# A change to a kernel

A Trainium2 kernel in raw Bass. Each change is traced through the code before it is run; then its result is given, and at the end why.

## The inputs

From the reference program:

~~~python
D_MODEL = 1024
BATCH = 1
SEQ = 256
DEPTH = 2
N_MIXERS = 2
N_CONV = (DEPTH + 1) // 2
N_ATTN = DEPTH // 2
CONV_WIDTH = 31
N_HEADS = 8
HEAD_DIM = D_MODEL // (2 * N_HEADS)
V_DIM = 2 * HEAD_DIM
Q_BLOCK = 128
NUM_BUCKETS = 32
MAX_EXACT = NUM_BUCKETS // 2
MAX_DISTANCE = 128
D_FF = int(math.ceil(8 * D_MODEL / 3 / 256) * 256)
PLE_DIM = 256
EPS = 1e-6
DEPTH_2 = 1
CHUNK = 64
SGU_BLOCK = 128
D_A = 1024
A_GROUPS = 8
A_GROUP_DIM = D_A // A_GROUPS
D_B = 1024
POOL_WINDOWS = (2, 4, 8, 16)
B_GROUPS = len(POOL_WINDOWS)
B_GROUP_DIM = D_B // B_GROUPS
D_C = 1024
CONV_WIDTH_2 = 3
N_BRANCH = 3
SPLIT_SIZES = (D_A, D_A, D_A, D_B, D_B, D_C, D_C, D_C, D_C, N_BRANCH * D_MODEL)
N_IN = sum(SPLIT_SIZES)
SPLIT_OFFSETS = tuple(int(o) for o in np.cumsum(SPLIT_SIZES)[:-1])
RMS_EPS = 1e-6
LN_EPS = 1e-5
_drawn_inputs = setup_inputs
def setup_inputs(seed=0):
    out = dict(first_inputs(seed))
    for name, value in second_inputs(seed + 1).items():
        if name != "x":
            out[name + "_2"] = value
    return out
def setup_inputs(seed=0):
    import zlib
    import numpy as np
    out = dict(_drawn_inputs(seed))
    spreads = {}
    factors = {'conv_b_pw1': 3.064,
     'conv_ln_b': 3.394,
     'attn_q_norm_g': 2.681,
     'attn_k_norm_g': 2.743,
     'attn_lambda_k2': 4.135,
     'ple_norm_g': 5.14,
     'sgu_ln_g_2': 8.0,
     'sgu_ln_b_2': 48.807,
     'sgu_b_2': 8.0,
     'pool_b_2': 8.0,
     'pool_scale_2': 3.62,
     'conv_b_2': 50.073,
     'attn_lambda_k1': 2.856}
    for name, (base, spread) in spreads.items():
        noise = np.random.default_rng([zlib.crc32(name.encode()), seed]).standard_normal(out[name].shape)
        drawn = base * np.exp(spread * noise) if base else spread * noise
        out[name] = __import__('jax').numpy.asarray(drawn.astype(out[name].dtype))
    for name, factor in factors.items():
        out[name] = (out[name] * factor).astype(out[name].dtype)
    return out
~~~

## The kernel

This version passes the check below. Parts that the changes do not touch are left out, as marked.

~~~python
import math
from contextlib import ExitStack
import numpy as np
import concourse.bass as bass
from concourse import mybir
F32 = mybir.dt.float32
F32R = mybir.dt.float32r
I32 = mybir.dt.int32
ALU = mybir.AluOpType
ACT = mybir.ActivationFunctionType
AX = mybir.AxisListType.X
P = 128
SEQ, D = 256, 1024
TT = SEQ // P
# ... lines 15 to 21 left out
EPS = 1e-6
# ... lines 23 to 54 left out
def build(nc, ws, x_tok, p_feat, par, rows, lam_rows, rel, onehot, sgu_w, pool_m, toep, u_scr, out):
    ctx = ExitStack()
    with ctx:
# ... lines 58 to 70 left out
        ident = sb("ident", [P, P])
        ones = sb("ones", [P, P])
        st = sb("st", [P, 96])
        st2 = sb("st2", [P, 64])
# ... lines 75 to 106 left out
        wide = view(10992, 3, SEQ)
        y_sum = wide[:, 0, :]
# ... lines 109 to 155 left out
        pe_filled = sem("pe_filled")
# ... lines 157 to 159 left out
        def S(name):
            if name not in ev:
                ev[name] = sem(name)
            return ev[name]
# ... lines 164 to 175 left out
        def _(sp):
# ... lines 177 to 190 left out
        def _(pe):
# ... lines 192 to 240 left out
            def transpose_job(key, src, wait, gain):
# ... lines 242 to 245 left out
                for k in range(4):
                    ins = pe.transpose(banks[b][:, k * P:(k + 1) * P], src[:, k * P:(k + 1) * P], ident[:, :])
# ... lines 248 to 289 left out
            def ffn(layer, m):
                g0 = G[f"ffn{layer}"]
                def hidden_job(i):
# ... lines 293 to 295 left out
                    for t in range(TT):
                        pe.wait_ge(S("hidden"), 2 * (GU * layer + i) + t + 1)
                        for k in range(2):
                            ins = pe.transpose(banks[b][:, k * SEQ + t * P:k * SEQ + (t + 1) * P],
                                               hid[:, t, k * P:(k + 1) * P], ident[:, :])
# ... lines 301 to 339 left out
            def keep_warm(times, b):
                begin(b)
                for _ in range(times):
                    pe.transpose(banks[b][:, 0:P], ident[:, :], ident[:, :])
            def keep_busy(times, b):
                begin(b)
                for _ in range(times):
                    pe.matmul(banks[b][:, 0:P], ones[:, :], ident[:, :], start=True, stop=True)
# ... lines 348 to 351 left out
            end("bias", 4, pe.matmul(banks[4][0:HEADS, 0:384], rel_t[:, :], onehot_t[:, :], start=True, stop=True))
# ... lines 353 to 398 left out
            end("var", 7, ins, release=(S("y_r"), 1))
# ... lines 400 to 423 left out
            def weights(hd):
                def go():
# ... lines 426 to 429 left out
                    for k in range(3):
                        ins = pe.transpose(banks[b][:, k * P:(k + 1) * P], wt[:, hd % 2, k * P:(k + 1) * P], ident[:, :])
# ... lines 432 to 484 left out
            for t in range(TT):
                ins = pe.matmul(banks[4][:, t * P:(t + 1) * P], ones[:, :], diag[:, t, :], start=True, stop=True)
# ... lines 487 to 525 left out
                w = f // 2
                dst = banks[b][:, (f % 2) * SEQ:(f % 2 + 1) * SEQ]
                fs = slice(f * P, (f + 1) * P)
                pe.matmul(dst, av[:, 0, fs], pm[:, w, 0:SEQ], start=True, stop=False)
                ins = pe.matmul(dst[:, P:SEQ], av[:, 1, fs], pm[:, w, SEQ:384], start=False, stop=True)
                if f % 2:
                    end(("pool", w), b, ins)
            token_chunk(("bz", 1), G["bz"] + 2, x_hi, x_lo)
            g = G["poolw"]
            lo_ready(pe, g)
            for w in range(4):
                pe.wait_ge(*filled[("pool", w)][3])
            for n in range(2):
                for t in range(TT):
                    b = 4 * n + t
                    begin(b)
                    for w in (2 * n, 2 * n + 1):
                        for k in range(2):
                            c = slice((2 * w + k) * 256, (2 * w + k + 1) * 256)
                            ins = mm3(banks[b][:, (w % 2) * 256:(w % 2 + 1) * 256], tok(z_hi, 2 * w + k, t),
                                      tok(z_lo, 2 * w + k, t), w_hi[:, g % SPLIT, c], w_lo[:, g % SPLIT, c],
                                      k == 0, k == 1)
                    end(("pooled", n, t), b, ins, g if n == 1 and t == 1 else None)
            token_chunk(("gb", 0), G["gb"], x_hi, x_lo)
            token_chunk(("gb", 1), G["gb"] + 2, x_hi, x_lo, between=y_jobs("yb", au, 0))
            for n in range(2):
                token_chunk(("wb", n), G["wb"] + 2 * n, z_hi, z_lo, ready=job_ready("yb") if n == 0 else None,
                            hooks={(0, 0): [y_jobs("yb", au, 1)]} if n == 0 else {})
            for j in range(KB):
                for a in range(2):
                    feature_piece(("cc", j, a), G["cc"] + 2 * j + a, 4 + (2 * j + a) % 4,
                                  (S("c_zr"), j + 1) if a else None)
            for n in range(2):
                token_chunk(("gc", n), G["gc"] + 2 * n, x_hi, x_lo)
            def c_ready(a):
                pe.wait_ge(S("yc_split"), 4 * a + 4)
            token_chunk(("wc", 0), G["wc"], z_hi, z_lo, ready=c_ready)
            token_chunk(("wc", 1), G["wc"] + 2, z_hi, z_lo, between=y_jobs("merged", merged, 0))
            for n in range(2):
                token_chunk(("wout", n), G["wout"] + 2 * n, x_hi, x_lo, ready=job_ready("merged") if n == 0 else None,
                            hooks={(0, 0): [y_jobs("merged", merged, 1)]} if n == 0 else {},
                            release=h_release(6, n))
        def take(eng, key):
            s, v, b, _ = filled[key]
            eng.wait_ge(s, v)
            return banks[b], bank_free[b]
        def freed(eng, key):
            eng.wait_ge(*filled[key][3])
        @block.gpsimd
        def _(pool):
            n = [0]
            def link(ins):
                n[0] += 1
                ins.then_inc(pool_step, 1)
                pool.wait_ge(pool_step, n[0])
            link(pool.memset(ident[:, :], 0.0))
            pool.affine_select(out=ident[:, :], in_=ident[:, :], compare_op=ALU.not_equal, fill=1.0, base=0,
                               pattern=[[-1, P]], channel_multiplier=1).then_inc(S("consts"), 1)
            pool.memset(ones[:, :], 1.0).then_inc(S("consts"), 1)
# ... lines 585 to 590 stand in the diff
            pool.dma_start(lam_t[:, :, :], bass.AP(lam_rows.tensor, 0, [[0, P], [HD, 4], [1, HD]])).then_inc(S("ld_lam"), 16)
            pool.wait_ge(S("x_ss"), 2)
            link(pool.tensor_scalar(st2[:, 60:62], st[:, 80:82], 1.0 / D, EPS, ALU.mult, ALU.add))
            pool.tensor_tensor(st2[:, 48:50], st2[:, 60:62], st2[:, 56:58], ALU.pow).then_inc(S("x_r"), 1)
            def build_taps(i):
                at = PCOL["dw_q"] + ROUNDS * QUADS * i
                pool.tensor_tensor(taps_of[:, i, :, :, :].rearrange("p q j c -> p (q j) c"),
                                   lanes.unsqueeze(1).to_broadcast([P, ROUNDS * QUADS, LANE]),
                                   prm[:, at:at + ROUNDS * QUADS].unsqueeze(2).to_broadcast([P, ROUNDS * QUADS, LANE]),
                                   ALU.mult).then_inc(S("taps_built"), 1)
            def low(g):
                pool.wait_ge(hi_done, g + 1)
                pool.tensor_tensor(w_lo[:, g % SPLIT, :], raw[:, g % RAW, :], w_hi[:, g % SPLIT, :].bitcast(F32),
                                   ALU.subtract).then_inc(S("lo_pool"), 1)
            pool.wait_ge(S("ld_par"), 16)
            pool.wait_ge(S("lanes"), 1)
            build_taps(0)
            low(2)
            low(3)
            build_taps(1)
            low(4)
            build_taps(2)
            low(5)
            build_taps(3)
            for g in range(6, 11):
                low(g)
            pool.dma_start(row_b2, bcast(rows, 0)).then_inc(S("ld_b2"), 16)
            pool.wait_ge(S("bias_row"), 2)
            pool.dma_start(toep, bias_row[:, :].unsqueeze(1).to_broadcast([HEADS, P, 384])).then_inc(S("toep_out"), 16)
            pool.wait_ge(S("ld_b2"), 16)
            pool.wait_ge(S("v_split"), 4)
            for n_ in range(2):
                for t in range(TT):
                    c = slice(n_ * 512, (n_ + 1) * 512)
                    pool.tensor_tensor(h[:, t, c], h[:, t, c], row_b2[:, c], ALU.add).then_inc(S("h_biased"), 1)
            pool.wait_ge(S("h_done"), 4)
            pool.wait_ge(S("toep_out"), 16)
            pool.dma_start(toep_t[:, :, 0:SEQ], bass.AP(toep.tensor, P - 1, [[383, P], [P * 384, HEADS], [1, SEQ]])) \
                .then_inc(S("ld_toep"), 16)
            pool.dma_start(toep_t[:, :, SEQ:384], bass.AP(toep.tensor, 2 * P - 1, [[383, P], [P * 384, HEADS], [1, P]])) \
                .then_inc(S("ld_toep"), 16)
            pool.wait_ge(S("h_done"), 16)
            pool.dma_start(ln_row, bcast(rows, 1, 2)).then_inc(S("ld_sgu"), 16)
            pool.dma_start(sgu_t, sgu_w).then_inc(S("ld_sgu"), 16)
            pool.wait_ge(S("ld_sgu"), 32)
            pool.memset(sgu_t[HD:P, :, 0:HD], 0.0).then_inc(S("sgu_masked"), 1)
            pool.wait_ge(S("h_done"), 24)
            pool.dma_start(pm, pool_m).then_inc(S("ld_pm"), 16)
            pool.wait_ge(S("sgu_ready"), 2)
            pool.dma_start(pool_row, bcast(rows, 3, 2)).then_inc(S("ld_pool"), 16)
            for t in range(TT):
                for q in range(2):
                    freed(pool, ("mixed", t, q))
            pool.dma_start(final_row, bcast(rows, 5)).then_inc(S("ld_final"), 16)
            for t in range(TT):
                pool.wait_ge(S("h_ss"), 27 + t)
                link(pool.tensor_tensor(st[:, 8 + t:9 + t], st[:, t:t + 1], st[:, 2 + t:3 + t], ALU.add))
                link(pool.tensor_scalar(st2[:, 58 + t:59 + t], st[:, 8 + t:9 + t], 1.0 / D, EPS, ALU.mult, ALU.add))
                pool.tensor_tensor(st2[:, 12 + t:13 + t], st2[:, 58 + t:59 + t], st2[:, 56:57], ALU.pow).then_inc(S("out_r"), 1)
        @block.scalar
        def _(act):
            fed = [0]
            def feed(to):
                while fed[0] <= min(to, NPIECE - 1):
                    g = fed[0]
                    act.wait_ge(raw_loaded[g % RAW], 16 * (g // RAW + 1))
                    if g >= SPLIT:
                        act.wait_ge(w_used, g - SPLIT + 1)
                    act.activation(w_hi[:, g % SPLIT, :], raw[:, g % RAW, :], ACT.Copy).then_inc(hi_done, 1)
                    fed[0] += 1
            def ahead(g):
                feed(g + SPLIT - 1)
            tables = [0]
# ... lines 664 to 670 stand in the diff
                act.activation(dst[:, k0:k0 + 4, w], src, ACT.Copy).then_inc(S("t_hi"), 1)
            def h_split(m, n):
                for t in range(TT):
                    split_hi((m, n, t), x_hi, 4 * n, slice(t * P, (t + 1) * P))
            def h_stats(m, n):
                for t in range(TT):
                    act.wait_ge(S("h_done"), 4 * m + 2 * n + t + 1)
                    if 4 * m + 2 * n >= 2:
                        act.wait_ge(S("h_ss"), 4 * m + 2 * n + t - 1)
                    act.activation((junk if m < 6 else junk_f)[:, t * 512:(t + 1) * 512], h[:, t, n * 512:(n + 1) * 512],
                                   ACT.Square, accum_out=st[:, 4 * (m % 2) + 2 * n + t:4 * (m % 2) + 2 * n + t + 1]) \
                       .then_inc(S("h_ss"), 1)
            def plain_hi(key, dst, k0, w):
                bank, _ = take(act, ("tr",) + key)
                src = bank[:, :].rearrange("p (k c) -> p k c", k=4)
                act.activation(dst[:, k0:k0 + 4, w], src, ACT.Copy).then_inc(S("t_hi"), 1)
            def ffn(layer, m):
                g0 = G[f"ffn{layer}"]
                def hidden_hi(i):
                    bank, _ = take(act, ("tr", "hid", layer, i))
                    k0 = (2 * i) % KB
                    act.activation(z_hi[:, k0:k0 + 2, :], bank[:, :].rearrange("p (k s) -> p k s", k=2),
                                   ACT.Copy).then_inc(S("t_hi"), 1)
                for i in range(GU):
                    g = g0 + gu_at(i)
                    ahead(g)
                    if i:
                        hidden_hi(i - 1)
                        ahead(g + 1)
                    else:
                        act.wait_ge(S("r_done"), m + 1)
                    for t in range(TT):
                        bank, _ = take(act, (("gu", layer, i), t))
                        if i:
                            act.wait_ge(S("hidden"), 2 * (GU * layer + i - 1) + t + 1)
                        act.activation(silu_t[:, t, :], bank[:, 0:256], ACT.Silu,
                                       scale=st2[:, 2 * m + t:2 * m + t + 1]).then_inc(S("silu"), 1)
                        if i == 0 and t == 0:
                            ahead(g + 1)
                    if i >= 2 and i % 2 == 0:
                        ahead(g0 + down_at(i // 2 - 1))
                        ahead(g0 + down_at(i // 2 - 1) + 1)
                hidden_hi(GU - 1)
                ahead(g0 + 32)
                h_split(m + 1, 0)
                h_stats(m + 1, 0)
                h_stats(m + 1, 1)
                table(ACT.Sigmoid)
                h_split(m + 1, 1)
            gates = [0]
            def ple(layer, m):
                g0 = G[f"ple{layer}"]
                for n in range(2):
                    ahead(g0 + 2 * n)
                    if n:
                        h_split(m + 1, 0)
                        h_stats(m + 1, 0)
                    ahead(g0 + 2 * n + 1)
                    for t in range(TT):
# ... lines 730 to 734 left out
                        act.activation(gate_t[:, t, :], bank[:, :], ACT.Sigmoid,
                                       scale=st2[:, 2 * m + t:2 * m + t + 1]).then_inc(free, 1)
# ... lines 737 to 747 left out
            for t in range(TT):
                act.wait_ge(S(f"ld_h{t}"), 16)
                act.activation(sq_x[:, t, :], h[:, t, :], ACT.Square, accum_out=st[:, 80 + t:81 + t]) \
                   .then_inc(S("x_ss"), 1)
            act.wait_ge(S("ld_par"), 16)
            act.wait_ge(S("x_r"), 1)
            act.activation(x_s[:, 0, :], h[:, 0, :], ACT.Copy, scale=st2[:, 48:49]).then_inc(S("x_scaled"), 1)
            act.dma_start(p_t0, p_feat[0]).then_inc(S("ld_p0"), 16)
            act.dma_start(p_t1[:, :, :], p_feat[1]).then_inc(S("ld_p1"), 16)
            feed(0)
            h_split("x", 0)
            h_split("x", 1)
            feed(2)
            def sigmoid(f):
                q = PW_AT[f]
                bank, _ = take(act, ("pw1", f))
                if q >= 2:
                    act.wait_ge(S("u"), q - 1)
                act.activation(sig[:, q % 2, :], bank[:, SEQ:2 * SEQ], ACT.Sigmoid, bias=col("b_g", f)).then_inc(S("sig"), 1)
            def conv_out(f):
                bank, _ = take(act, ("conv", f))
                act.activation(y[:, f, :], bank[:, 0:SEQ], ACT.Identity, bias=col("dw_b", f)).then_inc(S("conv_pe"), 1)
            act.wait_ge(S("consts"), 4)
            def store(f):
                act.wait_ge(S("u"), PW_AT[f] + 1)
                act.dma_start(u_scr[f - CONV_PE], u_pad[:, slot[f], :]).then_inc(S("u_out"), 16)
            def spread(f):
                i = f - CONV_PE
                act.wait_ge(S("u_out"), 16 * (i + 1))
                if i >= 3:
                    take(act, ("conv", f - 3))
                for t0 in range(4):
                    act.dma_start(u_rows[i % 3][t0 * LANE:(t0 + 1) * LANE, :, :],
                                  bass.AP(u_scr.tensor, i * P * PADDED + t0, [[PADDED, LANE], [LANE * PADDED, QUADS], [1, SPREAD]])) \
                       .then_inc(S(f"ld_u{i % 3}"), 16)
            sigmoid(0)
            feed(3)
            sigmoid(4)
            feed(4)
            store(4)
            p_split(0)
            spread(4)
            sigmoid(1)
            feed(5)
            sigmoid(5)
            feed(6)
            store(5)
            conv_out(4)
            spread(5)
            sigmoid(2)
            feed(7)
            sigmoid(6)
            feed(8)
            store(6)
            conv_out(5)
            spread(6)
            sigmoid(3)
            feed(9)
            sigmoid(7)
            store(7)
            feed(10)
# ... lines 809 to 817 stand in the diff
            for f in range(KB):
                act.wait_ge(S("scaled"), f // 2 + 1)
                act.activation(v_f[:, f, :], y[:, f, :], ACT.Silu, scale=col("ln_g", f), bias=col("ln_b", f)) \
                   .then_inc(S("v_act"), 1)
                if f % 2:
                    if f == KB - 1:
                        take(act, ("proj", 0, 1, 1))
                    act.wait_ge(S("v_act"), f + 1)
                    act.activation(z_hi[:, f - 1:f + 1, :], v_f[:, f - 1:f + 1, :], ACT.Copy).then_inc(S("v_hi"), 1)
            for t, n_ in ((1, 0), (1, 1)):
                bank, free = take(act, ("proj", 0, t, n_))
                act.activation(pp[:, t, n_ * 512:(n_ + 1) * 512], bank[:, :], ACT.Copy).then_inc(free, 1)
            ahead(G["pw2"] + 2)
            ahead(G["pw2"] + 3)
            h_split(0, 0)
            h_stats(0, 0)
            h_stats(0, 1)
            h_split(0, 1)
            ffn(0, 0)
            ple(0, 1)
            ahead(G["qkv"])
            act.wait_ge(S("lam_sum"), 1)
            act.activation(st[:, 90:92], st[:, 88:90], ACT.Exp).then_inc(S("lam_exp"), 1)
            p_split(1)
            feed(G["qkv"] + 3)
            act.wait_ge(S("r_done"), 3)
            act.wait_ge(S("attn_small"), 3)
            g = G["qkv"]
            def qk_evac(hg, i):
                for t in range(TT):
                    bank, free = take(act, (("qk"[i], hg), t))
                    if hg:
                        freed(act, ("tr", "qk", 0, i, t))
                    act.activation(qk_t[:, i, t, :], bank[:, :], ACT.Copy, scale=st2[:, 4 + t:5 + t]).then_inc(free, 1)
                for t in range(TT):
                    freed(act, (("qk"[i], hg), t))
                    if 2 * hg + i:
                        act.wait_ge(S("qk_ss"), 4 * hg + 2 * i + t - 1)
                    act.activation(sq_t[:, t, :], qk_t[:, i, t, :], ACT.Square).then_inc(S("qk_sq"), 1)
            def qk_features(hg, i):
                for t in range(TT):
                    bank, free = take(act, ("tr", "qk", hg, i, t))
                    if hg:
                        take(act, ("lg", 3, 1))
                    act.activation((q_f, k_f)[i][:, :, t * P:(t + 1) * P],
                                   bank[:, :].rearrange("p (j s) -> p j s", j=4), ACT.Copy,
                                   scale=st[:, 92 + i:93 + i]).then_inc(free, 1)
            def exps(hd):
                act.wait_ge(S("lg_read"), 2 * hd + 2)
                v, c0 = lg[hd % 2], 4 * (hd % 2)
                for lo, w, c in ((0, SEQ, 2), (SEQ, SEQ, 3), (2 * SEQ, P, 0), (2 * SEQ + P, P, 1)):
                    ins = act.activation(v[:, lo:lo + w], v[:, lo:lo + w], ACT.Exp, scale=-1.0,
                                         bias=st[:, 64 + c0 + c:65 + c0 + c], accum_out=st[:, 72 + c0 + c:73 + c0 + c])
                ins.then_inc(S("exps"), 1)
            def weights(hd):
                bank, free = take(act, ("tr", "w", hd))
                act.activation(w_f[hd], bank[:, 0:384], ACT.Copy).then_inc(S("w_copied"), 1)
            def v_evac(hg):
                for t in range(TT):
                    bank, free = take(act, (("v", hg), t))
                    act.activation(vv[:, t, hg * 512:(hg + 1) * 512], bank[:, :], ACT.Copy, scale=st2[:, 4 + t:5 + t]) \
                       .then_inc(S("v_copied"), 1)
            def o_squares(pair):
                freed(act, ("pv", pair))
                for j in range(4):
# ... lines 883 to 885 left out
                    act.activation(sq_o[:, j % 2, :], oo[:, t, hd * P:(hd + 1) * P], ACT.Square,
                                   accum_out=st[:, 48 + 8 * (hd // 4) + 4 * t + hd % 4:
                                                49 + 8 * (hd // 4) + 4 * t + hd % 4]).then_inc(S("o_ss"), 1)
            def o_hi(n):
                for t in range(TT):
                    bank, _ = take(act, ("tr", "o", n, t))
                    act.activation(z_hi[:, 4 * n:4 * n + 4, t * P:(t + 1) * P], bank[:, :].rearrange("p (k c) -> p k c", k=4),
                                   ACT.Copy, scale=st[:, 95:96]).then_inc(S("t_hi"), 1)
# ... lines 894 to 942 left out
            table(ACT.Silu)
# ... lines 944 to 947 left out
            table(ACT.Gelu_apprx_tanh)
            act.wait_ge(S("r_done"), 6)
            def evac(name, func, dst, extra=None, accum=None, sig=None):
                for n in range(2):
                    ahead(G[name] + 2 * n + 1)
                    for t in range(TT):
# ... lines 954 to 956 left out
                        act.activation(dst[:, t, n * 512:(n + 1) * 512], bank[:, :], func, scale=st2[:, 10 + t:11 + t],
                                       **({"accum_out": accum[:, 2 * t + n:2 * t + n + 1]} if accum is not None else {})) \
                           .then_inc(free, 1)
            evac("av", ACT.Gelu_apprx_tanh, av, accum=st[:, 16:20])
            ahead(G["au"])
            act.wait_ge(S("v_mean"), 1)
            for t in range(TT):
                act.activation(junk_v[:, t, :], av[:, t, :], ACT.Square, bias=st[:, 20 + t:21 + t],
                               accum_out=st[:, 22 + t:23 + t]).then_inc(S("v_var"), 1)
            evac("au", ACT.Gelu_apprx_tanh, au)
            evac("az", ACT.Silu, az)
            for n in range(2):
# ... lines 969 to 973 left out
                for t in range(TT):
                    bank, free = take(act, (("ga", n), t))
                    act.activation(gate[:, t, n * 512:(n + 1) * 512], bank[:, :], ACT.Sigmoid,
                                   scale=st2[:, 10 + t:11 + t]).then_inc(free, 1)
# ... lines 978 to 981 left out
            for n in range(2):
                if n:
                    for w in range(4):
                        bank, _ = take(act, ("pool", w))
# ... lines 986 to 988 left out
                for t in range(TT):
# ... lines 990 to 992 left out
                    act.activation(az[:, t, n * 512:(n + 1) * 512], bank[:, :], ACT.Silu,
                                   scale=st2[:, 10 + t:11 + t]).then_inc(free, 1)
            ahead(G["poolw"])
            for n in range(2):
# ... lines 997 to 1001 left out
                for t in range(TT):
                    bank, free = take(act, (("gb", n), t))
                    freed(act, (("wa", n), t))
                    act.activation(gate[:, t, n * 512:(n + 1) * 512], bank[:, :], ACT.Sigmoid,
                                   scale=st2[:, 10 + t:11 + t]).then_inc(free, 1)
# ... lines 1007 to 1010 left out
            for j in range(KB):
# ... lines 1012 to 1020 left out
                act.activation(c_s[:, s, :], c_z[:, s, :], ACT.Silu).then_inc(S("c_silu"), 1)
                act.wait_ge(S("yc"), j + 1)
                act.activation(z_hi[:, j, :], c_f[:, s, :], ACT.Copy).then_inc(S("yc_hi"), 1)
            for n in range(2):
                ahead(G["gc"] + 2 * n + 1)
                for t in range(TT):
                    bank, free = take(act, (("gc", n), t))
                    freed(act, (("wb", n), t))
                    act.activation(gate[:, t, n * 512:(n + 1) * 512], bank[:, :], ACT.Sigmoid,
                                   scale=st2[:, 10 + t:11 + t]).then_inc(free, 1)
# ... lines 1031 to 1041 left out
            act.activation(av[:, 0, :], av[:, 0, :], ACT.Copy, scale=st2[:, 12:13]).then_inc(S("out_ready_0"), 1)
        @block.vector
        def _(dve):
            fed = [0]
            n = [0]
            def link(ins):
                n[0] += 1
                ins.then_inc(dve_step, 1)
                dve.wait_ge(dve_step, n[0])
# ... lines 1051 to 1061 left out
            def rsqrt(src, v, yy, tmp, scale, eps, done, fill={}):
                if not isinstance(src, list):
                    src, v, yy, tmp = [src], [v], [yy], [tmp]
                ts, tt, stt = dve.tensor_scalar, dve.tensor_tensor, dve.scalar_tensor_tensor
                steps = [lambda i: ts(v[i], src[i], scale, eps, ALU.mult, ALU.add),
                         lambda i: ts(yy[i].bitcast(I32), v[i].bitcast(I32), 1, None, ALU.logical_shift_right),
                         lambda i: ts(yy[i].bitcast(I32), yy[i].bitcast(I32), -1.0, float(0x5F3759DF), ALU.mult, ALU.add)]
                steps += [lambda i: tt(tmp[i], yy[i], yy[i], ALU.mult),
                          lambda i: stt(out=tmp[i], in0=v[i], scalar=-0.5, in1=tmp[i], op0=ALU.mult, op1=ALU.mult),
                          lambda i: stt(out=yy[i], in0=tmp[i], scalar=1.5, in1=yy[i], op0=ALU.add, op1=ALU.mult)] * 3
                at = [0] * len(src)
                for j, step in enumerate(steps):
                    for i in range(len(src)):
                        if j:
                            dve.wait_ge(dve_step, at[i])
                        ins = step(i)
                        if j == len(steps) - 1 and i == len(src) - 1:
                            ins.then_inc(done, 1)
                        else:
                            n[0] += 1
                            at[i] = n[0]
                            ins.then_inc(dve_step, 1)
                    if j in fill:
                        fill[j]()
                if len(src) > 1:
                    dve.wait_ge(dve_step, n[0])
# ... lines 1088 to 1090 left out
            def gain_block(key, gain):
# ... lines 1092 to 1095 left out
                dve.tensor_tensor(stage[:, s, :].rearrange("p (k c) -> p k c", k=4),
                                  bank[:, :].rearrange("p (k c) -> p k c", k=4),
                                  gain.unsqueeze(2).to_broadcast([P, 4, P]), ALU.mult).then_inc(free, 1)
# ... lines 1099 to 1111 left out
            def h_factor(m, fill={}):
                dve.wait_ge(S("h_ss"), 4 * m + 4)
                c = 4 * (m % 2)
                link(dve.tensor_tensor(st[:, 8:10], st[:, c:c + 2], st[:, c + 2:c + 4], ALU.add))
                c = slice(2 * m, 2 * m + 2)
                rsqrt(st[:, 8:10], st2[:, 60:62], st2[:, c], st2[:, 62:64], 1.0 / D, EPS, S("r_done"),
# ... lines 1118 to 1126 left out
            def ffn(layer, m, gname):
# ... lines 1128 to 1136 left out
                for i in range(GU):
# ... lines 1138 to 1142 left out
                    for t in range(TT):
                        bank, free = take(dve, (("gu", layer, i), t))
                        dve.wait_ge(S("silu"), 2 * (GU * layer + i) + t + 1)
                        dve.scalar_tensor_tensor(out=hid[:, t, :], in0=bank[:, 256:512],
                                                 scalar=st2[:, 2 * m + t:2 * m + t + 1], in1=silu_t[:, t, :],
# ... lines 1148 to 1161 left out
            def add_h(key, n, t):
                bank, free = take(dve, key)
                hs = h[:, t, n * 512:(n + 1) * 512]
                dve.tensor_tensor(hs, hs, bank[:, :], ALU.add).then_inc(S("h_done"), 1)
            def ple(layer, m, gname):
                g0 = G[f"ple{layer}"]
                for n in range(2):
# ... lines 1169 to 1172 left out
                    for t in range(TT):
# ... lines 1174 to 1177 left out
                        dve.tensor_tensor(h[:, t, c], h[:, t, c], prod_t[:, t, :], ALU.add).then_inc(S("h_done"), 1)
# ... lines 1179 to 1186 left out
            dve.tensor_reduce(lanes, ident[:, :].rearrange("p (s c) -> p c s", s=QUADS), AX, ALU.add).then_inc(S("lanes"), 1)
# ... lines 1188 to 1190 left out
            dve.tensor_scalar(x_s[:, 1, :], h[:, 1, :], st2[:, 49:50], None, ALU.mult).then_inc(S("x_scaled_1"), 1)
            for t in range(TT):
                gain_block(("x", 0, t), col("conv_g", 0, 4))
            feed(0)
            for n_ in range(2):
                for t in range(TT):
                    if n_:
                        gain_block(("x", 1, t), col("conv_g", 4, 4))
                for t in range(TT):
                    split_lo(("x", n_, t), x_hi, x_lo, 4 * n_, slice(t * P, (t + 1) * P))
            feed(2)
            dve.wait_ge(S("consts"), 4)
            def gated(f):
                q = PW_AT[f]
                bank, free = take(dve, ("pw1", f))
                dve.wait_ge(S("sig"), q + 1)
                if f == CONV_PE + 3:
                    dve.wait_ge(S("u_out"), 16)
                dve.scalar_tensor_tensor(out=u_pad[:, slot[f], TAPS - 1:TAPS - 1 + SEQ], in0=bank[:, 0:SEQ], scalar=col("b_a", f),
                                         in1=sig[:, q % 2, :], op0=ALU.add, op1=ALU.mult).then_inc(S("u"), 1)
            def taps_on_vector(f, side):
                last = [0, 0]
                dve.wait_ge(S("u"), PW_AT[f] + 1)
                if f:
                    dve.wait_ge(S("conv"), f)
                sums = (banks[6][:, 0:SEQ], banks[6][:, SEQ:2 * SEQ])
                for tap in range(TAPS):
                    if tap in side:
                        side[tap]()
                    c, shifted, w = tap % 2, u_pad[:, slot[f], tap:tap + SEQ], col("dw_w", f * TAPS + tap)
                    if tap == 0:
                        ins = dve.tensor_scalar(sums[0], shifted, w, col("dw_b", f), ALU.mult, ALU.add)
                    elif tap == 1:
                        ins = dve.tensor_scalar(sums[1], shifted, w, None, ALU.mult)
                    else:
                        dve.wait_ge(dve_step, last[c])
                        ins = dve.scalar_tensor_tensor(out=y_odd[:, f % 2, :] if tap == TAPS - 2 else sums[c], in0=shifted, scalar=w, in1=sums[c],
                                                       op0=ALU.mult, op1=ALU.add)
                    n[0] += 1
                    ins.then_inc(dve_step, 1)
                    last[c] = n[0]
                dve.wait_ge(dve_step, n[0])
                dve.tensor_tensor(y[:, f, :], sums[0], y_odd[:, f % 2, :], ALU.add).then_inc(S("conv"), 1)
            bank, free = take(dve, "bias")
            dve.tensor_copy(bias_row[:, 0:SEQ], bank[0:HEADS, 0:SEQ]).then_inc(free, 1)
            freed(dve, "bias")
            dve.tensor_scalar(bias_row[:, 0:1], bias_row[:, 0:1], 1.0, None, ALU.mult).then_inc(S("bias_row"), 1)
            dve.memset(bias_row[:, SEQ:384], NEG).then_inc(S("bias_row"), 1)
            gated(0)
            taps_on_vector(0, {12: lambda: gated(4), 20: lambda: p_split(0), 26: lambda: gated(1)})
            taps_on_vector(1, {6: lambda: gated(5), 30: lambda: gated(2)})
            taps_on_vector(2, {12: lambda: gated(6), 30: lambda: gated(3)})
            taps_on_vector(3, {13: lambda: gated(7)})
            bank, free = take(dve, "mean")
            dve.wait_ge(S("conv_pe"), KB - CONV_PE)
            dve.wait_ge(S("conv"), CONV_PE)
            for i in range(4):
                k = slice(2 * i, 2 * i + 2)
                dve.tensor_tensor(y[:, k, :], y[:, k, :], bank[:, 0:SEQ].unsqueeze(1).to_broadcast([P, 2, SEQ]),
                                  ALU.subtract).then_inc(S("centred"), 1)
# ... lines 1251 to 1258 stand in the diff
                dve.tensor_tensor(y[:, k, :], y[:, k, :], wide[:, 1:2, :].to_broadcast([P, 2, SEQ]), ALU.mult) \
                   .then_inc(S("scaled"), 1)
            def v_split(i):
                k = slice(2 * i, 2 * i + 2)
                dve.wait_ge(S("v_act"), 2 * i + 2)
                dve.wait_ge(S("v_hi"), i + 1)
                dve.tensor_tensor(z_lo[:, k, :], v_f[:, k, :], z_hi[:, k, :].bitcast(F32), ALU.subtract) \
                   .then_inc(S("v_split"), 1)
            scaled(0)
            scaled(1)
            scaled(2)
            v_split(0)
            scaled(3)
            v_split(1)
            v_split(2)
            v_split(3)
            ahead(G["pw2"] + 1)
            dve.wait_ge(S("h_biased"), 2)
            for t in range(TT):
                add_h((("pw2", 0), t), 0, t)
            ahead(G["pw2"] + 2)
            h_split(0, 0, "ffn_g0")
            ahead(G["pw2"] + 3)
            dve.wait_ge(S("h_biased"), 4)
            for t in range(TT):
                add_h((("pw2", 1), t), 1, t)
            h_split_factor(0, "ffn_g0")
            ffn(0, 0, "ple_g0")
            dve.wait_ge(S("ld_lam"), 16)
            link(dve.tensor_tensor(lam_t[:, 0:4:2, :], lam_t[:, 0:4:2, :], lam_t[:, 1:4:2, :], ALU.mult))
            dve.tensor_reduce(st[:, 88:90], lam_t[:, 0:4:2, :], AX, ALU.add).then_inc(S("lam_sum"), 1)
            dve.tensor_scalar(st[:, 92:93], col("q_g"), HD ** -0.5, None, ALU.mult).then_inc(S("attn_small"), 1)
            dve.tensor_scalar(st[:, 93:94], col("k_g"), 1.0, None, ALU.mult).then_inc(S("attn_small"), 1)
            dve.tensor_scalar(st[:, 95:96], col("sub_g"), 1.0 - LAMBDA_INIT, None, ALU.mult).then_inc(S("attn_small"), 1)
            ple(0, 1, "attn_g")
            ahead(G["qkv"])
            dve.wait_ge(S("lam_exp"), 1)
            link(dve.tensor_tensor(st[:, 94:95], st[:, 91:92], st[:, 90:91], ALU.subtract))
            link(dve.tensor_scalar(st[:, 94:95], st[:, 94:95], -LAMBDA_INIT, None, ALU.add))
            p_split(1)
            g = G["qkv"]
            def qk_norm(hg, i):
                for t in range(TT):
                    dve.wait_ge(S("qk_sq"), 4 * hg + 2 * i + t + 1)
                    c = 16 + 16 * i + 8 * t
                    dve.tensor_reduce(st[:, c:c + 8], sq_t[:, t, :].rearrange("p (g d) -> p g d", d=HD), AX, ALU.add) \
                       .then_inc(S("qk_ss"), 1)
                dve.wait_ge(S("qk_ss"), 4 * hg + 2 * i + 2)
                c = 16 + 16 * i
                rsqrt(st[:, c:c + 16], qk_v, st2[:, c:c + 16], qk_tmp, 1.0 / HD, EPS, S("qk_r"))
                dve.wait_ge(S("qk_r"), 2 * hg + i + 1)
                for t in range(TT):
                    v = qk_t[:, i, t, :].rearrange("p (g d) -> p g d", d=HD)
                    c = 16 + 16 * i + 8 * t
                    dve.tensor_tensor(v, v, st2[:, c:c + 8].unsqueeze(2).to_broadcast([P, 8, HD]), ALU.mult) \
                       .then_inc(S("qk_normed"), 1)
            def masked(hd):
                v, c0 = lg[hd % 2], 64 + 4 * (hd % 2)
                if hd >= 2:
                    dve.wait_ge(S("w_mix"), hd - 1)
                for c in range(2):
                    bank, _ = take(dve, ("lg", hd, c))
                    for lo, w, k0, a in ((c * SEQ, SEQ, 0, 2 + c), (2 * SEQ + c * P, P, SEQ, c)):
                        ins = dve.tensor_tensor_reduce(v[:, lo:lo + w], bank[:, k0:k0 + w], toep_t[:, hd, k0:k0 + w],
                                                       -1.0, 3.0e38, ALU.add, ALU.min, st[:, c0 + a:c0 + a + 1])
                    ins.then_inc(S("lg_read"), 1)
            def mix(hd):
                dve.wait_ge(S("exps"), hd + 1)
                s, v, p = st[:, 72 + 4 * (hd % 2):76 + 4 * (hd % 2)], lg[hd % 2], hd % 2
                link(dve.reciprocal(rec[:, hd, :], s))
                link(dve.scalar_tensor_tensor(out=st2[:, 52 + 2 * p:54 + 2 * p], in0=rec[:, hd, 1:4:2], scalar=st[:, 94:95],
# ... lines 1330 to 1332 left out
                dve.scalar_tensor_tensor(out=wt[:, p, 0:SEQ], in0=v[:, SEQ:2 * SEQ], scalar=st2[:, 53 + 2 * p:54 + 2 * p],
                                         in1=v[:, 0:SEQ], op0=ALU.mult, op1=ALU.add)
                dve.scalar_tensor_tensor(out=wt[:, p, SEQ:384], in0=v[:, 2 * SEQ + P:768],
                                         scalar=st2[:, 52 + 2 * p:53 + 2 * p], in1=v[:, 2 * SEQ:2 * SEQ + P],
                                         op0=ALU.mult, op1=ALU.add).then_inc(S("w_mix"), 1)
            def o_evac(pair):
                bank, free = take(dve, ("pv", pair))
                dve.tensor_tensor(oo[:, :, 2 * pair * P:(2 * pair + 2) * P].rearrange("p t (h d) -> p t h d", h=2),
                                  bank[:, :].rearrange("p (t h d) -> p t h d", t=TT, h=2),
                                  rec[:, 2 * pair:2 * pair + 2, 0:4:2].rearrange("p h t -> p t h").unsqueeze(3)
                                  .to_broadcast([P, TT, 2, P]), ALU.mult).then_inc(free, 1)
            def o_norm(n_):
                dve.wait_ge(S("o_ss"), 8 * n_ + 8)
                c = slice(48 + 8 * n_, 56 + 8 * n_)
                rsqrt(st[:, c], qk_v[:, 0:8], st2[:, 16 + 8 * n_:24 + 8 * n_], qk_tmp[:, 0:8], 1.0 / P, EPS, S("o_r"))
                dve.wait_ge(S("o_r"), n_ + 1)
                for t in range(TT):
                    v = oo[:, t, n_ * 512:(n_ + 1) * 512].rearrange("p (g d) -> p g d", d=P)
                    f = st2[:, 16 + 8 * n_ + 4 * t:20 + 8 * n_ + 4 * t]
                    dve.tensor_tensor(v, v, f.unsqueeze(2).to_broadcast([P, 4, P]), ALU.mult).then_inc(S("o_normed"), 1)
            def o_split(n_):
                for t in range(TT):
# ... lines 1355 to 1358 left out
                    dve.scalar_tensor_tensor(out=z_lo[:, k, c], in0=bank[:, :].rearrange("p (k c) -> p k c", k=4),
                                             scalar=st[:, 95:96], in1=z_hi[:, k, c].bitcast(F32), op0=ALU.mult,
# ... lines 1361 to 1415 left out
            link(dve.tensor_tensor(st[:, 20:22], st[:, 16:20:2], st[:, 17:20:2], ALU.add))
            dve.tensor_scalar(st[:, 20:22], st[:, 20:22], -1.0 / D, None, ALU.mult).then_inc(S("v_mean"), 1)
# ... lines 1418 to 1420 left out
            rsqrt(st[:, 22:24], st2[:, 60:62], st2[:, 22:24], st2[:, 62:64], 1.0 / D, LN_EPS_2, S("v_r"))
            dve.wait_ge(S("v_r"), 1)
            dve.wait_ge(S("ld_sgu"), 32)
            for t in range(TT):
                link(dve.tensor_scalar(av[:, t, :], av[:, t, :], st[:, 20 + t:21 + t], st2[:, 22 + t:23 + t],
                                       ALU.add, ALU.mult))
                link(dve.tensor_tensor(av[:, t, :], av[:, t, :], ln_row[:, 0, :], ALU.mult))
                dve.tensor_tensor(av[:, t, :], av[:, t, :], ln_row[:, 1, :], ALU.add).then_inc(S("sgu_ready"), 1)
                if t:
                    ahead(G["au"] + 1)
            for t in range(TT):
                dve.tensor_scalar(diag[:, t, :], ident[:, :], st2[:, 10 + t:11 + t], None, ALU.mult).then_inc(S("diag"), 1)
# ... lines 1433 to 1436 left out
            link(dve.tensor_tensor(rb2, rb, rb, ALU.mult))
            ahead(G["az"] + 1)
            for n_ in range(2):
                for t in range(TT):
                    bank, free = take(dve, ("mixed", t, n_))
                    freed(dve, (("au", n_), t))
                    for j in range(4):
                        gi = 4 * n_ + j
                        c = slice(gi * P, (gi + 1) * P)
                        ins = dve.scalar_tensor_tensor(out=au[:, t, c], in0=bank[:, j * P:(j + 1) * P],
                                                       scalar=col("sgu_b", gi), in1=au[:, t, c], op0=ALU.add, op1=ALU.mult)
# ... lines 1448 to 1477 left out
            for n_ in range(2):
                c = slice(n_ * 512, (n_ + 1) * 512)
                for t in range(TT):
                    bank, free = take(dve, ("pooled", n_, t))
                    dve.tensor_tensor(au[:, t, c], bank[:, :], pool_row[:, 0, c], ALU.add).then_inc(free, 1)
# ... lines 1483 to 1495 left out
            def merge(name, gate_name, done):
                for n_ in range(2):
                    ahead(G[name] + 2 * n_ + 1)
                    c = slice(n_ * 512, (n_ + 1) * 512)
                    for t in range(TT):
# ... lines 1501 to 1504 left out
                        dve.tensor_tensor(merged[:, t, c], merged[:, t, c], tmp[:, t, :], ALU.add).then_inc(S(done), 1)
# ... lines 1506 to 1513 left out
            for j in range(KB):
# ... lines 1515 to 1521 left out
                link(dve.tensor_tensor(c_pad[:, s, 2:], c_y[:, s, :], rb2, ALU.mult))
                link(dve.tensor_scalar(c_y[:, s, :], c_pad[:, s, 0:SEQ], col("c3_w", 3 * j), col("c3_b", j),
                                       ALU.mult, ALU.add))
                for k in (1, 2):
                    link(dve.scalar_tensor_tensor(out=c_y[:, s, :], in0=c_pad[:, s, k:k + SEQ],
                                                  scalar=col("c3_w", 3 * j + k), in1=c_y[:, s, :],
                                                  op0=ALU.mult, op1=ALU.add))
                ahead(g + 1)
                bank, _ = take(dve, ("cc", j, 1))
# ... lines 1531 to 1533 left out
                link(dve.tensor_tensor(c_y[:, s, :], c_y[:, s, :], c_b[:, s, :], ALU.mult))
# ... lines 1535 to 1555 left out
            dve.tensor_scalar(av[:, 1, :], av[:, 1, :], st2[:, 13:14], None, ALU.mult).then_inc(S("out_ready_1"), 1)
# ... lines 1557 to 1597 left out
        both = np.stack([a["ffn_w_gate"][l].reshape(D, GU, 256), a["ffn_w_up"][l].reshape(D, GU, 256)], 2)             .reshape(D, GU * 512)
# ... lines 1599 to 1668 left out
~~~

## The check

Each version is built for the chip and then run in the instruction-level simulator with its race detector on. The run must end, and the outputs must be finite and agree with the reference within bounds. A version can fail by a data race, a semaphore race, a deadlock, NaN or inf, wrong values, a read of memory that it has not written, or a refusal by the build. The simulator fills memory that was never written with NaN and refuses most reads of bytes that still belong to an earlier tile.

## Change 1, to the kernel above

~~~diff
--- before.py
+++ after.py
@@ -585,6 +585,7 @@
             pool.memset(inv_d, 1.0 / D).then_inc(S("consts"), 1)
             pool.memset(u_pad[:, :, TAPS - 1 + SEQ:PADDED], 0.0)
             pool.memset(u_pad[:, :, 0:TAPS - 1], 0.0).then_inc(S("consts"), 1)
+            pool.memset(st2[:, 14:15], EPS).then_inc(S("eps"), 1)
             link(pool.memset(st2[:, 56:58], -0.5))
             pool.dma_start(rel_t[:, :], rel).then_inc(S("ld_bias"), 16)
             pool.dma_start(onehot_t[:, :], onehot).then_inc(S("ld_bias"), 16)
@@ -664,7 +665,7 @@
             def table(func):
                 c = 10 + tables[0]
                 tables[0] += 1
-                act.activation(st[:, c:c + 1], ident[:, 0:1], func)
+                act.activation(st[:, c:c + 1], ones[:, 0:1], func)
             def split_hi(key, dst, k0, w):
                 freed(act, ("tr",) + key)
                 src = stage[:, job_no[key] % 2, :].rearrange("p (k c) -> p k c", k=4)
@@ -809,9 +810,14 @@
             spread(7)
             conv_out(6)
             conv_out(7)
+            table(ACT.Abs_reciprocal_sqrt)
             for f in range(4):
                 act.wait_ge(S("centred"), f + 1)
                 act.activation(sq[:, 2 * f:2 * f + 2, :], y[:, 2 * f:2 * f + 2, :], ACT.Square).then_inc(S("y_sq"), 1)
+            act.wait_ge(S("eps"), 1)
+            bank, _ = take(act, "var")
+            act.activation(wide[:, 1, :], bank[:, 0:SEQ], ACT.Abs_reciprocal_sqrt, bias=st2[:, 14:15]).then_inc(S("y_seed"), 1)
+            table(ACT.Silu)
             for t, n_ in ((0, 0), (0, 1)):
                 bank, free = take(act, ("proj", 0, t, n_))
                 act.activation(pp[:, t, n_ * 512:(n_ + 1) * 512], bank[:, :], ACT.Copy).then_inc(free, 1)
@@ -1251,8 +1257,14 @@
             feed(9)
             dve.wait_ge(S("centred"), 4)
             bank, free = take(dve, "var")
-            rsqrt([bank[:, t * P:(t + 1) * P] for t in range(TT)], *[[wide[:, i, t * P:(t + 1) * P] for t in range(TT)]
-                                                                     for i in range(3)], 1.0, EPS, S("y_r"))
+            dve.tensor_scalar(wide[:, 0, :], bank[:, 0:SEQ], EPS, None, ALU.add).then_inc(S("y_v"), 1)
+            dve.wait_ge(S("y_seed"), 1)
+            link(dve.tensor_tensor(wide[:, 2, :], wide[:, 1, :], wide[:, 1, :], ALU.mult))
+            dve.wait_ge(S("y_v"), 1)
+            link(dve.scalar_tensor_tensor(out=wide[:, 2, :], in0=wide[:, 0, :], scalar=-0.5, in1=wide[:, 2, :],
+                                          op0=ALU.mult, op1=ALU.mult))
+            dve.scalar_tensor_tensor(out=wide[:, 1, :], in0=wide[:, 2, :], scalar=1.5, in1=wide[:, 1, :],
+                                     op0=ALU.add, op1=ALU.mult).then_inc(S("y_r"), 1)
             dve.wait_ge(S("y_r"), 1)
             def scaled(i):
                 k = slice(2 * i, 2 * i + 2)
~~~

### Trace

1. Hunks in order.
 - Pool: `pool.memset(st2[:, 14:15], EPS)` increments the new semaphore `eps`. It touches one column of `st2`.
 - `table(func)`: the input changes from `ident[:, 0:1]` to `ones[:, 0:1]`. The output is still column `10 + tables[0]` of `st`.
 - Scalar: two added `table` calls, a wait on `eps`, a take of `"var"` (bank 7), and an `Abs_reciprocal_sqrt` ACTIVATE from `bank[:, 0:SEQ]` into `wide[:, 1, :]`, which increments `y_seed`.
 - Vector: the two-way `rsqrt` over bank 7 is replaced by one `tensor_scalar` from bank 7 into `wide[:, 0, :]` (increments `y_v`) and three SBUF steps ending in `y_r`. The removed `rsqrt` takes its internal `dve_step` waits with it.

2. Is column 14 of `st2` free? `h_factor(m)` writes `st2[:, 2m:2m+2]`. For m = 0 that is 0:2, and for m = 5 it is 10:12. The final factor uses 12:14 (`st2[:, 12 + t:13 + t]`). `qk_norm` starts at 16 and the x factor uses 48:50. `link(pool.memset(st2[:, 56:58], -0.5))` is elsewhere. Column 14 has no other printed writer, and `act.wait_ge(S("eps"), 1)` precedes the only read.

3. Does the memset disturb Pool's counting? It increments `eps`, not `pool_step`. `link` still counts its own increments, so the next `link` waits on its own value.

4. Why `ones`, and is it written? Column 0 of `ident` is 0 on 127 partitions, where a reciprocal root gives infinity. A column of 1.0 gives 1. The two added calls come after `act.wait_ge(S("consts"), 4)`, which covers the memset of `ones`. An earlier call in lines 737 to 747 cannot be judged, as those lines are left out. A wait there at `consts` 1 would cover `ident` but not `ones`.

5. Do the two extra calls push the `table` column too far? The printed calls are one Sigmoid per `ffn` (two), one Silu late and one Gelu. With the two new ones that is six: columns 10 to 15. Column 16 belongs to `qk_ss` and later to the `accum_out` of `av`. Calls in left-out lines (end of `ple`, Exp for attention) may raise the count to 16 or above. The written values are never used, and the total cannot be formed here. This stays a secondary risk.

6. Vector arithmetic. `wide[:, 0, :]` = var + EPS. `wide[:, 2, :]` = s·s, linked, then −0.5·v·s², linked, then s·(1.5 + …) into `wide[:, 1, :]`. That is one Newton step from seed s ≈ 1/√(var+EPS), where `bias=st2[:, 14:15]` supplies the EPS. If the seed is a close approximation, its relative error e becomes about 1.5e², well below fp32 concern. The formula holds.

7. Are the SBUF reads ordered? `dve.wait_ge(S("y_seed"), 1)` covers the Scalar write of `wide[:, 1, :]`. `dve.wait_ge(S("y_v"), 1)` covers Vector's own write of `wide[:, 0, :]`. Both intermediate steps are linked. The final write is followed by the kept `dve.wait_ge(S("y_r"), 1)` before `scaled(0)`. All closed.

8. `y_sum` aliases `wide[:, 0, :]`. The old first step also wrote that slice after the same take of `"var"`, on the same engine, so the point of overwrite has not moved. Scalar's write to `wide[:, 1, :]` follows `"var"`, whose inputs are the squares of centred `y`. That puts it after Vector's four `centred` operations.

9. Could Scalar's new wait block? It now waits for `"var"` before evacuating `("proj", 0, 0, 0)` and `("proj", 0, 0, 1)`. The squares that feed `"var"` are issued before this wait, so that input is available. A cycle needs PE to wait for a `proj` bank release ahead of the `"var"` matmuls. The PE order lies in the left-out lines 353 to 398, so no cycle can be shown.

10. Bank 7 release: `end("var", 7, ins, release=(S("y_r"), 1))`. `y_r` comes after Vector's own read (`y_v` waited) and after Scalar's read (`y_seed` waited). The next PE writer of bank 7 is ordered after both readers.

11. How do the two readers of bank 7 relate to each other? Scalar runs `take(act, "var")` and then reads `bank[:, 0:SEQ]`. Vector runs `take(dve, "var")` and immediately issues `dve.tensor_scalar(wide[:, 0, :], bank[:, 0:SEQ], EPS, ...)`. Both takes wait on the same PE increment. `dve.wait_ge(S("y_seed"), 1)` stands after the `tensor_scalar`, and Scalar has no wait on `y_v`. When the last `"var"` matmul completes, both engines stream 256 columns from bank 7 on all four quadrants. Vector has done its `centred` wait and Scalar has issued its squares, so both are normally parked there.

12. Is a read against a read harmless? The Trainium skill's PSUM page says no. Any two different engines touching one bank in the same 32-partition quadrant at once raise `PSUM_COLLISION`, Scalar read with Vector read included, and the readers mostly get wrong data. In other printed places where both engines read one bank, a wait falls between them. In `gated`, `dve.wait_ge(S("sig"), q + 1)` precedes the read of the `pw1` bank. In `ffn`, `dve.wait_ge(S("silu"), ...)` precedes the read of columns 256:512. Here the `y_seed` wait sits one instruction too late to serve that purpose.

13. Operand legality. The Scalar input is fp32 PSUM, its output SBUF, and its bias a `[P, 1]` SBUF column. Vector's one PSUM input is within its limit. The skill warns about `Rsqrt` and `Reciprocal` accuracy but does not discuss `Abs_reciprocal_sqrt`, so a refusal cannot be derived.

14. Weighing. The arithmetic, the SBUF ordering and the bank release hold. The table column total, the wait before an early `ones` read and the PE order rest on unseen lines. The fault visible in print is the unordered pair of reads of bank 7 by Scalar and Vector, both released by one event. The forecast is a PSUM bank conflict reported as a race. The main doubt is whether the detector counts two reads of one bank.

Verdict before the run: it fails with a data race (chance of passing: 40 in 100).

### Result

The version failed with a data race.

~~~text
PsumBankConflict: PSUM bank conflict (core 0): Activation READ(bank7) and the earlier DVE READ(bank7) both use PSUM bank 7, partitions 0-31, and nothing orders them: the earlier instruction is DVE instruction #157 and engine Activation is only synchronized with DVE instructions through #156.
Prior Instruction I-8076 : DVE TensorScalarPtr wait:S[pe_filled]>=11 out=[dt.float32@arena_set+10992:[[17664, 128], [1, 256]]] in=[dt.float32@bank7_set:[[512, 128], [1, 256]], 0.000001] op0=AluOpType.add reverse0=False op1=AluOpType.bypass reverse1=False apply_transpose=False is_tensor_scalar_addr=False is_scalar_tensor_tensor=False is_tensor_tensor_scan=False negate_second_output=False  update:S[y_v]++1
Current Instruction I-6557 : ACT Activation wait:S[pe_filled]>=11 out=[dt.float32@arena_set+11248:[[17664, 128], [1, 256]]] in=[dt.float32@bank7_set:[[512, 128], [1, 256]], dt.float32@st2_set+14:[[64, 128], [1, 1]], 1, 0] func=ActivationFunctionType.Abs_reciprocal_sqrt  update:S[y_seed]++1
Prior Instruction Traceback:
  File 
~~~

## Trying a fix

Steps 11 and 12 found it: the Activation read of bank 7 and DVE #157, the TensorScalarPtr updating `y_v`, both wait only for `pe_filled` >= 11. A repair can order the pair; moving the existing `y_seed` wait ahead of Vector's read does so without a new semaphore.

~~~diff
--- before.py
+++ after.py
@@ -1258,6 +1258,6 @@
             dve.wait_ge(S("centred"), 4)
             bank, free = take(dve, "var")
+            dve.wait_ge(S("y_seed"), 1)
             dve.tensor_scalar(wide[:, 0, :], bank[:, 0:SEQ], EPS, None, ALU.add).then_inc(S("y_v"), 1)
-            dve.wait_ge(S("y_seed"), 1)
             link(dve.tensor_tensor(wide[:, 2, :], wide[:, 1, :], wide[:, 1, :], ALU.mult))
             dve.wait_ge(S("y_v"), 1)
~~~

Scalar's read completes before `y_seed` rises, so Vector's read can no longer meet it. No wait cycle is added: Vector already waited for `y_seed` one instruction later, and Scalar needs nothing from that instruction. `y_r` still follows both reads. The remaining risk is the `table` counter: two more calls may push a later dummy write to column 16 or above of `st`, beside Vector's attention statistics. Accuracy of the seed is a smaller doubt. Chance of passing: 77 in 100.

The patched version passed the check.

The pass confirms that waiting for `y_seed` before Vector's bank read orders the pair; it cures the fault in the simulator's model, and the patched version was not run on a chip. Only the overlap of Vector's EPS addition with Scalar's read is given up.

## Why change 1 failed

The deciding rule comes from the Trainium skill's PSUM page: no two engines may be at once in one bank and quadrant, reads included. It measures Scalar reads against Vector reads on trn2 as a collision error with mostly wrong data, so a chip whose two reads overlap is harmed. Before the change, the printed code gave the variance bank one reader here, Vector's `rsqrt`.

The trace in hindsight. Steps 11 and 12 decided it.

The result settles step 14's doubt, since the checker does count two reads of one bank. The patched version keeps the Scalar `table` calls, the `"var"` take before `proj` and `ones` as input. Its pass closes, in the simulator, the doubts of steps 4, 5, 9 and 13. It also keeps the single Newton round, so the outputs within bounds support step 6's judgement, which was conditional on a close seed. Steps 4, 5 and 9 rested partly on left-out lines, and said so; step 11's "normally parked" was a guess about timing that the ordering argument does not need.

To carry over. When a change brings a second engine to a PSUM bank, as reader or writer, in a 32-partition quadrant that another engine uses, check that the completion of one engine's access is ordered before the other's first access, by a semaphore or a chain of them. A shared wait on the producing matmul and a later wait for the result do not order the two reads.
